# A change to a kernel

A Trainium2 kernel in raw Bass. Each change is traced through the code before it is run; then its result is given, and at the end why.

## The inputs

From the reference program:

~~~python
D_MODEL = 1024
BATCH = 1
SEQ = 256
DEPTH = 2
CTX_LEN = 256
GRID_W = 64
N_MIXERS = 2
N_LAYERS_A = (DEPTH + 1) // 2
N_LAYERS_B = DEPTH // 2
BRANCH_WIDTH = D_MODEL
DA_HEAD_DIM = 64
DA_HEADS = BRANCH_WIDTH // (2 * DA_HEAD_DIM)
DA_QK_WIDTH = DA_HEADS * 2 * DA_HEAD_DIM
DA_IN_WIDTH = 2 * DA_QK_WIDTH + 2 * BRANCH_WIDTH
GQ_HEAD_DIM = 128
GQ_HEADS = BRANCH_WIDTH // GQ_HEAD_DIM
GQ_KV_HEADS = 2
GQ_Q_WIDTH = GQ_HEADS * GQ_HEAD_DIM
GQ_KV_WIDTH = GQ_KV_HEADS * GQ_HEAD_DIM
GQ_IN_WIDTH = GQ_Q_WIDTH + 2 * GQ_KV_WIDTH + BRANCH_WIDTH
ROPE_THETA = 10000.0
Q_BLOCK = 128
NORM_EPS = 1e-6
DEPTH_2 = 1
CHUNK = 64
HEAD_DIM = 64
MIX_WIDTH = D_MODEL
A_WIDTH = MIX_WIDTH // 2
B_WIDTH = MIX_WIDTH - A_WIDTH
A_HEADS = A_WIDTH // HEAD_DIM
B_HEADS = B_WIDTH // HEAD_DIM
KV_LATENT = 128
IDX_HEADS = 4
IDX_DIM = 32
TOPK_MAX = 256
NUM_BUCKETS = 32
MAX_DISTANCE = 128
ROPE_BASE = 10000.0
RMS_EPS = 1e-6
GN_EPS = 1e-5
IN_WIDTH = sum(IN_SIZES)
_drawn_inputs = setup_inputs
def setup_inputs(seed=0):
    out = dict(first_inputs(seed))
    for name, value in second_inputs(seed + 1).items():
        if name != "x":
            out[name + "_2"] = value
    return out
def setup_inputs(seed=0):
    import zlib
    import numpy as np
    out = dict(_drawn_inputs(seed))
    spreads = {}
    factors = {'b_qk_g': 3.729,
     'q_norm_w_2': 8.0,
     'k_norm_w_2': 8.0,
     'kv_norm_w_2': 8.0,
     'rel_bias_2': 14.674,
     'ret_gn_w_2': 103.063,
     'ret_gn_b_2': 93.225,
     'norm2_w_2': 13.773}
    for name, (base, spread) in spreads.items():
        noise = np.random.default_rng([zlib.crc32(name.encode()), seed]).standard_normal(out[name].shape)
        drawn = base * np.exp(spread * noise) if base else spread * noise
        out[name] = __import__('jax').numpy.asarray(drawn.astype(out[name].dtype))
    for name, factor in factors.items():
        out[name] = (out[name] * factor).astype(out[name].dtype)
    return out
~~~

## The kernel

This version passes the check below. Parts that the changes do not touch are left out, as marked.

~~~python
import math
from contextlib import ExitStack
import concourse.bass as bass
from concourse import mybir
F32 = mybir.dt.float32
F32R = mybir.dt.float32r
ALU = mybir.AluOpType
ACTF = mybir.ActivationFunctionType
AX_X = mybir.AxisListType.X
P = 128
D = 1024
KT = D // P
XT = 2
NT = 4
COLS = 512
HALF_KT = 4
RING = 3
RAW = 6
# ... lines 19 to 29 left out
class Sequence:
    def __init__(self, moved):
        self.moved, self.count, self.last = moved, {}, None
    def note(self, ins, sem):
        self.count[sem.name] = self.count.get(sem.name, 0) + 1
        self.last = (sem, self.count[sem.name])
# ... lines 36 to 55 stand in the diff
            plan.append(("down", j - 1, 0))
    plan.append(("down", FFN_STEPS - 1, 0))
    return plan
GEMM_CHUNKS = {"ada0": 4, "in0": 8, "ada0g": 2, "ada1": 6, "out0": 2, "in1": 5, "out1": 2, "in2": 6, "out2": 2}
def gemm_tiles(stage, chunk):
    if stage.startswith("ada"):
        return [0]
    if stage in ("in0", "out0") or (stage, chunk) == ("in1", 2):
# ... lines 64 to 72 stand in the diff
    def put(name, bank):
        place[name] = (bank, len(order[bank]))
        order[bank].append(name)
    turn = [0]
    def gemm_unit(stage, c, t):
        put((stage, c, t), turn[0] % 2)
        turn[0] += 1
    def units(stage, chunks):
# ... lines 81 to 105 stand in the diff
    for p in range(NT * HEADS):
        put(("s0", p, 0), 2 + 2 * (p % 2))
        put(("s0", p, 1), 3 + 2 * (p % 2))
        put(("t0", p), 6)
        put(("pv0", p), 7)
# ... lines 111 to 120 stand in the diff
    to_feature("turn_o0", NT)
    units("out0", range(2))
    norm("norm1")
    units("in1", range(3))
# ... lines 125 to 130 stand in the diff
        put(("pv1", p), 7)
    units("in1", range(3, 5))
    to_feature("turn_o1", XT)
    units("out1", range(2))
    norm("norm2")
# ... lines 136 to 169 left out
def block_kernel(nc, a, out):
# ... lines 171 to 174 left out
    place = banks_plan()
    ctx = ExitStack()
    with ctx:
        def sb(name, shape, dt=F32):
            return ctx.enter_context(nc.sbuf_tensor(name, shape, dt))
        def sem(name):
            return ctx.enter_context(nc.semaphore(name))
        xs = sb("xs", [P, NT, D])
# ... lines 183 to 187 left out
        act_lo_f32 = sb("act_lo_as_f32", [P, NT * D])
# ... lines 189 to 195 left out
        sc = sb("sc", [P, 8, COLS])
# ... lines 197 to 221 left out
        gate1 = kT[:].rearrange("p h n -> p (h n)")[:, 3 * D:4 * D]
# ... lines 223 to 255 left out
        psum = ctx.enter_context(nc.psum_tensor("psum", [P, 8, COLS], F32))
# ... lines 257 to 263 left out
        s_v, s_a, s_g = sem("vector_seq"), sem("scalar_seq"), sem("pool_seq")
        s_cin, s_xin, s_par, s_par1, s_par2 = sem("consts_in"), sem("x_in"), sem("params_in"), sem("ada1_params_in"), sem("block2_in")
# ... lines 266 to 288 left out
        N_PAR, N_LATE = 3, 10
        mrow0g = gate0[:, 0, :]
# ... lines 291 to 297 stand in the diff
        ss_norm.update({("norm2", t): 8 + t for t in range(XT)})
        ss_norm.update({("norm3", t): 10 + t for t in range(XT)})
        ss_post = {("out0", t): 12 + 2 * t for t in range(NT)}
        ss_post.update({("out1", t): 20 + 2 * t for t in range(XT)})
        ss_lat, ss_ka = 24, 26
        def half_src(stage, c, h):
            rows = slice(h * HALF_KT * P, (h + 1) * HALF_KT * P)
# ... lines 305 to 340 left out
        for g, (stage, c, h) in enumerate(halves):
# ... lines 342 to 352 left out
        for n, (stage, c, h) in enumerate(loads):
# ... lines 354 to 356 left out
        for n, (stage, c, h) in enumerate(loads):
# ... lines 358 to 366 left out
        for stage, count in (("norm0", 8), ("turn_o0", 8), ("norm1", 8), ("turn_o1", 4), ("norm2", 8),
                             ("turn_o2", 4), ("norm3", 8), ("hidden", 2 * FFN_STEPS)):
# ... lines 369 to 371 left out
        norm_tiles = {"norm0": NT, "norm1": NT, "norm2": XT, "norm3": XT}
# ... lines 373 to 397 left out
        def _(sp):
            def load(dst, src, s):
                sp.dma_start(dst, src).then_inc(s, 16)
            def stream(n):
                if n >= RAW:
                    sp.wait_ge(*emptied[n - RAW])
                dst = raw_view(n)
                parts = half_src(*loads[n])
                if len(parts) == 1:
                    sp.dma_start(dst, parts[0]).then_inc(landed[n % RAW], 16)
# ... lines 408 to 413 stand in the diff
            load(vecs[32:40, :], a["norm1_w_2"].rearrange("l (k p) -> (l k) p", p=P), s_cin)
            load(vecs[40:48, :], a["norm2_w_2"].rearrange("l (k p) -> (l k) p", p=P), s_cin)
            load(vecs[48:96, :], a["ada_b"].rearrange("l (k p) -> (l k) p", p=P), s_cin)
            load(vecs[96:97, :], a["kv_norm_w_2"], s_cin)
            load(ident[:], a["k_ident"], s_cin)
            for c in ADA0_ORDER:
# ... lines 420 to 434 stand in the diff
                    load(gn_wb[:, 0, :], a["ret_gn_w_2"][0].partition_broadcast(P), s_par2)
                    load(gn_wb[:, 1, :], a["ret_gn_b_2"][0].partition_broadcast(P), s_par2)
                    load(onehot, a["k_onehot"], s_par2)
# ... lines 438 to 445 left out
            for t in range(XT):
                sp.wait_ge(s_outr, 2 * (t + 1))
                sp.dma_start(out[0, t * P:(t + 1) * P, :], xs[:, t, :]).then_inc(s_store, 16)
# ... lines 449 to 451 left out
        def bank_free(name):
            return free[place[name][0]]
        def finished(name):
            b, n = place[name]
            return full[b], n + 1
# ... lines 457 to 466 left out
        for stage, count in (("norm0", 8), ("turn_o0", 8), ("norm1", 8), ("turn_o1", 4), ("norm2", 8),
                             ("turn_o2", 4), ("norm3", 8), ("hidden", 2 * FFN_STEPS)):
# ... lines 469 to 492 left out
        def _(pe):
# ... lines 494 to 510 left out
            def gemm_unit(stage, c, t, parts=(0, 1)):
                name = (stage, c, t)
                o = begin(name) if parts[0] == 0 else psum[:, place[name][0], :]
                g0 = half_no[(stage, c, 0)]
                n = half_width(halves[g0])
                for h in parts:
                    pe.wait_ge(s_wlo, g0 + h + 1)
                    hi, lo = w_views(g0 + h)
                    for kk in range(HALF_KT):
                        k = h * HALF_KT + kk
                        act_ready(stage, c, t, k)
                        x_hi, x_lo = act_hi[:, k, tile_cols(t)], act_lo[:, k, tile_cols(t)]
                        pe.matmul(o[:, 0:n], x_hi, hi[:, kk, :], start=(k == 0), stop=False)
                        pe.matmul(o[:, 0:n], x_hi, lo[:, kk, :], start=False, stop=False)
                        mm = pe.matmul(o[:, 0:n], x_lo, hi[:, kk, :], start=False, stop=(k == KT - 1))
                    if h == 0 and t == (gemm_tiles(stage, c)[-1] if stage != "gu" else XT - 1):
                        mm.then_inc(s_wused, 1)
                if parts[-1] == 1:
                    mm.then_inc(bank_full(name), 1)
            def ada_half(stage, c, h):
                name = (stage, c, 0)
                o = psum[:, place[name][0], :] if h else begin(name)
                if stage == "ada0":
                    n = 2 * c + h
                    pe.wait_ge(ada0_landed[n], 16)
                    w = ada0_bufs[n]
                else:
                    n = load_no[(stage, c, h)]
                    pe.wait_ge(landed[n % RAW], landed_at[n])
                    w = raw_view(n)
                for kk in range(HALF_KT):
                    mm = pe.matmul(o[32 * kk:32 * kk + 32, :], cstat[:, h * HALF_KT + kk, :], w[:, kk, :],
                                   start=(h == 0), stop=(h == 1))
                if h:
                    mm.then_inc(bank_full(name), 1)
                elif stage != "ada0":
                    mm.then_inc(s_adaused, 1)
            def mod_columns(l, c):
                rows = mod_rows(l, c)
                pe.wait_ge(*moved((f"ada{l}", c, 0)))
                name = (f"mod{l}", c)
                o = begin(name)
                for blk in range(HALF_KT):
                    mm = pe.matmul(o[:, 2 * blk:2 * blk + 2], rows[:, blk * P:(blk + 1) * P], sel[:, :, 0],
                                   start=True, stop=True)
                mm.then_inc(bank_full(name), 1)
            def gate_row(l, s, c):
                rows = mod_rows(1, 4 + c) if l else mrow0g[:, c * COLS:(c + 1) * COLS]
                pe.wait_ge(*moved(("ada1", 4 + c, 0) if l else ("ada0g", c, 0)))
                name = (f"gate{l}", s, c)
                o = begin(name)
                pe.matmul(o, sel[:, s, :], rows,
                          start=True, stop=True).then_inc(bank_full(name), 1)
            def norm(stage, ks=range(KT)):
                for t in range(norm_tiles[stage]):
                    pe.wait_ge(s_xn, xn_base[stage] + t + 1)
                for k in ks:
                    o = begin((stage, k))
                    for t in range(norm_tiles[stage]):
                        mm = pe.transpose(o[:, tile_cols(t)], xn[:, t, k * P:(k + 1) * P], ident[:])
                    mm.then_inc(bank_full((stage, k)), 1)
# ... lines 572 to 596 left out
            def ada0(c):
                for h in range(2):
                    ada_half("ada0", c, h)
            ada0(0)
            ada0(2)
# ... lines 602 to 623 stand in the diff
            def scores0(p):
# ... lines 625 to 627 left out
                for s in range(2):
                    rows = slice(64 * s, 64 * s + 64)
                    o = begin(("s0", p, s))
                    pe.matmul(o[:, 0:n], qT[rows, h, tile_cols(t)], kT[rows, h, keys], start=True, stop=True).then_inc(bank_full(("s0", p, s)), 1)
# ... lines 632 to 646 left out
            def beside0(p):
# ... lines 648 to 657 stand in the diff
                turn_probs(("t0", p), sc[:, 4 + p % 2, :], NT if p < XT * HEADS else XT)
                if p:
                    beside0(p)
# ... lines 661 to 670 stand in the diff
                    to_feature("turn_o0", range(NT - 1, NT), zbuf)
                gemm_unit("out0", 0, t)
                if t == 0:
                    for c in range(2):
                        gate_row(0, 0, c)
# ... lines 676 to 678 left out
            norm("norm1")
            units = [(c, t) for c in range(3) for t in gemm_tiles("in1", c)]
            for n in range(len(units) + 2):
                if n < len(units):
# ... lines 683 to 688 stand in the diff
                t, h = divmod(p, HEADS)
# ... lines 690 to 731 left out
            for t in range(XT):
                for i in range(4):
                    rows = slice(32 * i, 32 * i + 32)
# ... lines 735 to 764 left out
            def ret_scores(h):
                rows = slice(64 * (h % 2), 64 * (h % 2) + 64)
# ... lines 767 to 783 left out
            def scores2(p):
                t, hp = divmod(p, 4)
                for e in range(2):
                    rows = slice(64 * e, 64 * e + 64)
# ... lines 788 to 854 left out
        def _(act):
            seq = Sequence(moved)
            done_halves = [0]
            def split_through(g):
                while done_halves[0] <= min(g, len(halves) - 1):
                    n = done_halves[0]
                    at, size = load_no[halves[n]], half_size(halves[n])
                    act.wait_ge(landed[at % RAW], landed_at[at])
                    if n >= RING:
                        act.wait_ge(*released[n - RING])
# ... lines 865 to 871 stand in the diff
                    if t == tiles[-1] and not before_norm:
# ... lines 873 to 879 stand in the diff
                    ins = act.activation(dst_junk, src, ACTF.Square)
                else:
# ... lines 882 to 892 stand in the diff
                        r = slice(0, XT * P)
                        seq.note(act.activation(sc[:, 4 + k % 4, r], psum[:, place[(stage, k)][0], r], ACTF.Identity,
# ... lines 895 to 904 stand in the diff
                for k in range(KT):
                    act.wait_ge(*finished((stage, k)))
                    seq.note(act.activation(act_hi[:, k, r], psum[:, place[(stage, k)][0], r], ACTF.Identity,
                                            scale=cols[:, c0 + k:c0 + k + 1], bias=zero[:]).then_inc(s_h, 1), s_h)
# ... lines 909 to 916 left out
            def move(dst, name, n=COLS, scale=1.0, wait_for=None):
                act.wait_ge(*finished(name))
                if wait_for:
                    act.wait_ge(*finished(wait_for))
                src = psum[:, place[name][0], 0:n]
                if len(dst.shape) == 3:
                    src = src.rearrange("p (k n) -> p k n", k=dst.shape[1])
                seq.freed(act.activation(dst, src, ACTF.Copy, scale=scale).then_inc(bank_free(name), 1), name)
# ... lines 925 to 935 stand in the diff
                           ss[:, t:t + 1])
# ... lines 937 to 950 stand in the diff
                _, c, t = name
                dst = (qT if c < 2 else kT)[:, 4 * (c % 2):4 * (c % 2) + 4, tile_cols(t)]
                move(dst, name, scale=0.125 if c < 2 else 1.0)
            def unit0(c, t):
# ... lines 955 to 964 stand in the diff
                run_chunk("in0", c, unit0)
            def exp0(p):
# ... lines 967 to 971 left out
                for s in range(2):
                    b = place[("s0", p, s)][0]
                    seq.freed(act.activation(sc[:, 2 * (p % 2) + s, 0:n], psum[:, b, 0:n], ACTF.Exp,
                                                 bias=nmax[:, p % 2, s:s + 1], accum_out=rsum[:, p % 2, s:s + 1]).then_inc(bank_free(("s0", p, s)), 1), ("s0", p, s))
            def out0(p):
                t, h = divmod(p, HEADS)
                move(qT[:, h, tile_cols(t)], ("pv0", p), n=P, scale=rinv[:, p % 2, 0:1])
            def beside0(p):
# ... lines 980 to 991 stand in the diff
            exp0(0)
            for p in range(NT * HEADS):
# ... lines 994 to 998 left out
                move(sc[:, 6 + p % 2, 0:n], ("t0", p), n=n, wait_for=("pv0", p - 2) if p >= 2 else None)
# ... lines 1000 to 1043 left out
            units1 = [(c, t) for c in range(3) for t in gemm_tiles("in1", c)]
# ... lines 1045 to 1051 left out
            def unit1(c, t):
# ... lines 1053 to 1058 left out
                if n >= 2:
                    act.wait_ge(s_powin, pow_at[("qk1", *units1[n - 2])][0] + 1)
                if c == 2:
# ... lines 1062 to 1069 stand in the diff
                act.wait_ge(s_mx, NT * HEADS + p + 1)
                if p >= 2:
                    act.wait_ge(*finished(("t1", p - 2)))
                b = place[("s1", p)][0]
                seq.freed(act.activation(sc[:, p % 2, :], psum[:, b, :], ACTF.Exp, bias=nmax[:, p % 2, 0:1],
                                             accum_out=rsum[:, p % 2, 0:1]).then_inc(bank_free(("s1", p)), 1), ("s1", p))
            exp1(0)
            z_units1 = [(c, t) for c in (3, 4) for t in range(XT)]
            for p in range(XT * HEADS):
# ... lines 1079 to 1082 left out
                move(sc[:, 6 + p % 2, :], ("t1", p), wait_for=("pv1", p - 2) if p >= 2 else None)
# ... lines 1084 to 1198 left out
        def _(pool):
# ... lines 1200 to 1242 left out
            for t in range(XT):
                pool.wait_ge(s_mark, t + 1)
                seq.note(pool.tensor_tensor(biasm[:, t], biasm[:, t], taken[:, t, :].unsqueeze(1).broadcast_to((P, HEADS, 256)),
                                            ALU.add).then_inc(s_masked, 1), s_masked)
            powers_through(("norm3", XT - 1))
        @block.vector
        def _(dve):
            seq = Sequence(moved)
            done_halves = [0]
            def split_through(g):
                while done_halves[0] <= min(g, len(halves) - 1):
                    n = done_halves[0]
                    r = slice(0, half_size(halves[n]))
                    dve.wait_ge(s_whi, n + 1)
                    at = load_no[halves[n]] % RAW
# ... lines 1258 to 1264 stand in the diff
                    if t == tiles[-1] and not before_norm:
# ... lines 1266 to 1272 stand in the diff
            def mean_power(key, sums, width, scale, eps=EPS):
                i, n, w = pow_at[key]
                assert i == seq.count.get(s_powin.name, 0) and w == width, key
                seq.note(dve.tensor_scalar(ms[:, n:n + w], sums, scale, eps, ALU.mult, ALU.add).then_inc(s_powin, 1), s_powin)
# ... lines 1277 to 1282 left out
            def norm_in(stage):
                tiles = norm_tiles[stage]
                for t in range(tiles):
                    squares((stage, t))
                    n0 = ss_norm[(stage, t)]
                    mean_power((stage, t), ss[:, n0:n0 + 1], 1, 1.0 / D)
# ... lines 1289 to 1306 stand in the diff
                    dve.wait_ge(s_h, h_base[stage] + k + 1)
                    seq.freed(dve.scalar_tensor_tensor(out=act_lo[:, k, r], in0=psum[:, place[(stage, k)][0], r],
                                                       scalar=cols[:, c0 + k:c0 + k + 1], in1=act_hi[:, k, r].bitcast(F32),
                                                       op0=ALU.mult, op1=ALU.subtract).then_inc(bank_free((stage, k)), 1), (stage, k))
            def to_feature(stage, tiles):
                dve.wait_ge(*finished(last_unit(before_act[stage])))
                for t in (range(tiles) if isinstance(tiles, int) else tiles):
                    for h in range(2):
# ... lines 1315 to 1318 left out
                        seq.freed(dve.tensor_tensor(act_lo[:, r, tile_cols(t)], ps,
                                                        act_hi[:, r, tile_cols(t)].bitcast(F32), ALU.subtract).then_inc(bank_free(name), 1), name)
# ... lines 1321 to 1351 left out
            for s in range(2):
                seq.note(dve.tensor_copy(cstat[:, :, 16 * s:16 * s + 16], cols[:, 8 * s:8 * s + 8].unsqueeze(2).broadcast_to((P, KT, 16)))
                         .then_inc(s_cst if s else s_v, 1), s_cst if s else s_v)
# ... lines 1355 to 1358 left out
            seq.note(dve.tensor_tensor(prod, pairs[:, :, 0, :], pairs[:, :, 1, :], ALU.mult).then_inc(s_v, 1), s_v)
            dve.wait_ge(*seq.last)
            seq.note(dve.tensor_reduce(lam_s[:, 0:2], prod, AX_X, ALU.add).then_inc(s_lamin, 1), s_lamin)
            def mod_sums(l, c):
                nm = (f"mod{l}", c)
                w, k0 = c // 2, HALF_KT * (c % 2)
                r = slice(k0, k0 + HALF_KT)
                dve.wait_ge(*finished(nm))
                ps = psum[:, place[nm][0], 0:8].rearrange("p (k s) -> p k s", s=2)
                b0 = C_ADAB + 24 * l + HALF_KT * c
                b = cols[:, b0:b0 + HALF_KT].unsqueeze(2).broadcast_to((P, HALF_KT, 2))
                seq.freed(dve.tensor_tensor(mod[:, l, 1 - w, r], ps, b, ALU.add).then_inc(bank_free(nm), 1), nm)
                if w:
                    dve.wait_ge(*seq.last)
                    g0 = C_PRE + 8 * l + k0
# ... lines 1374 to 1393 stand in the diff
                if c < 4:
                    dve.wait_ge(*finished(name))
                    ps = psum[:, place[name][0], :]
                    rot_free(("turn0", c, t))
                    if t < XT:
                        rope(ps, (rope_a[:, 0, t, :], rope_a[:, 1, t, :]), 8, 32, rot_buf(("turn0", c, t)), name)
# ... lines 1400 to 1407 stand in the diff
                n = NT * P if p < XT * HEADS else XT * P
                dve.wait_ge(*finished(("s0", p, 0)))
# ... lines 1410 to 1412 left out
            def comb0(p):
# ... lines 1414 to 1419 left out
                seq.note(dve.reciprocal(r[:, 0:2], rsum[:, p % 2, :]).then_inc(s_v, 1), s_v)
                dve.wait_ge(*seq.last)
                seq.note(dve.scalar_tensor_tensor(out=r[:, 2:3], in0=r[:, 1:2], scalar=neg_lambda,
                                                   in1=rsum[:, p % 2, 0:1], op0=ALU.mult, op1=ALU.mult).then_inc(s_v, 1), s_v)
# ... lines 1424 to 1426 left out
                seq.note(dve.scalar_tensor_tensor(out=sc[:, 4 + p % 2, 0:n], in0=sc[:, 2 * (p % 2) + 1, 0:n],
                                                   scalar=r[:, 2:3], in1=sc[:, 2 * (p % 2), 0:n],
                                                   op0=ALU.mult, op1=ALU.add).then_inc(s_comb, 1), s_comb)
            def gate_z(dst, name):
                dve.wait_ge(s_tanh, n_tanh[0] + 1)
                n_tanh[0] += 1
                seq.freed(dve.scalar_tensor_tensor(out=dst, in0=dst, scalar=1.0, in1=psum[:, place[name][0], :],
                                                       op0=ALU.add, op1=ALU.mult).then_inc(bank_free(name), 1), name)
            n_tanh = [0]
            def sub_mean(t):
# ... lines 1437 to 1439 left out
                seq.note(dve.tensor_reduce(ss[:, n0:n0 + 8], src, AX_X, ALU.add).then_inc(s_v, 1), s_v)
# ... lines 1441 to 1445 left out
            for p in range(NT * HEADS):
                comb0(p)
                if p + 1 < NT * HEADS:
# ... lines 1449 to 1476 stand in the diff
                    dve.wait_ge(*finished(("gate0", 0, c)))
# ... lines 1478 to 1484 stand in the diff
                        seq.note(dve.tensor_tensor(gate0[:, s, r], sc[:, 2 * c + s, :], gate0[:, 1, r], ALU.mult).then_inc(s_v, 1), s_v)
            gates0()
            def post_mean(l, t):
# ... lines 1488 to 1490 left out
                seq.note(dve.tensor_tensor(y_tok[:, t, 0:COLS], y_tok[:, t, 0:COLS], gate[:, 0:COLS], ALU.mult).then_inc(s_v, 1), s_v)
# ... lines 1492 to 1494 left out
                seq.note(dve.tensor_tensor(ss[:, n0:n0 + 1], ss[:, n0:n0 + 1], ss[:, n0 + 1:n0 + 2], ALU.add).then_inc(s_v, 1), s_v)
                dve.wait_ge(*seq.last)
                mean_power((f"post{l}", t), ss[:, n0:n0 + 1], 1, 1.0 / D)
                seq.freed(dve.tensor_tensor(y_tok[:, t, COLS:D], psum[:, place[name][0], :], gate[:, COLS:D],
                                            ALU.mult).then_inc(bank_free(name), 1), name)
            def residual(l, t):
                dve.wait_ge(*seq.last)
                seq.note(dve.scalar_tensor_tensor(out=xs[:, t, :], in0=y_tok[:, t, :], scalar=rs((f"post{l}", t)),
                                                   in1=xs[:, t, :], op0=ALU.mult, op1=ALU.add).then_inc(s_res, 1), s_res)
# ... lines 1504 to 1531 left out
            units1 = [(c, t) for c in range(3) for t in gemm_tiles("in1", c)]
            unit_no = {u: n for n, u in enumerate(units1)}
            def unit1(c, t):
# ... lines 1535 to 1540 left out
                seq.note(dve.tensor_reduce(ss[:, n0:n0 + w], sc[:, 5 + n % 2, 0:w * P].rearrange("p (h d) -> p h d", d=P),
                                            AX_X, ALU.add).then_inc(s_v, 1), s_v)
# ... lines 1543 to 1547 left out
                for h in range(w):
# ... lines 1549 to 1551 left out
                    if h == w - 1:
                        seq.freed(ins.then_inc(bank_free(name), 1), name)
                    else:
                        seq.note(ins.then_inc(s_v, 1), s_v)
                if t < XT:
# ... lines 1557 to 1564 stand in the diff
                if p >= 2:
                    dve.wait_ge(*moved(("s1", p - 2)))
                seq.note(dve.tensor_reduce(nmax[:, p % 2, 0:1], psum[:, b, :], AX_X, ALU.max, negate=True).then_inc(s_mx, 1), s_mx)
            def out1(p):
                t, h = divmod(p, HEADS)
                dve.wait_ge(*finished(("pv1", p)))
                seq.freed(dve.tensor_scalar(qT[:, h, tile_cols(t)], psum[:, 7, 0:P], rinv[:, p % 2, 0:1], None,
                                                ALU.mult).then_inc(bank_free(("pv1", p)), 1), ("pv1", p))
            z_units1 = [(c, t) for c in (3, 4) for t in range(XT)]
            dve.wait_ge(*seq.last)
            max1(0)
            for p in range(XT * HEADS):
                if p + 1 < XT * HEADS:
                    max1(p + 1)
                dve.wait_ge(*moved(("s1", p)))
                dve.wait_ge(*seq.last)
                seq.note(dve.reciprocal(rinv[:, p % 2, 0:1], rsum[:, p % 2, 0:1]).then_inc(s_rinv, 1), s_rinv)
                if p:
# ... lines 1583 to 1837 left out
def _constants():
# ... lines 1839 to 1846 left out
    rows, cols = tok // 64, tok % 64
# ... lines 1848 to 1888 left out
~~~

## The check

Each version is built for the chip and then run in the instruction-level simulator with its race detector on. The run must end, and the outputs must be finite and agree with the reference within bounds. A version can fail by a data race, a semaphore race, a deadlock, NaN or inf, wrong values, a read of memory that it has not written, or a refusal by the build. The simulator fills memory that was never written with NaN and refuses most reads of bytes that still belong to an earlier tile.

## Change 1, to the kernel above

~~~diff
--- before.py
+++ after.py
@@ -36,20 +36,24 @@
     def freed(self, ins, name):
         self.last = self.moved(name)
 ADA0_ORDER = [0, 2, 1, 3]
-BESIDE_IN0 = {1: ("ada0g", 0), 2: ("ada0g", 1), 3: ("ada1", 0), 4: ("ada1", 1)}
+BESIDE_IN0 = {(0, 3): ("ada0g", 0), (1, 1): ("ada0g", 1)}
+BESIDE_IN0.update({(2 + c, 1): ("ada1", c) for c in range(4)})
+BESIDE_IN1 = {(0, 0): 4, (1, 1): 5}
+GATE_IN1 = {(1, 0): 0, (2, 1): 1}
 def loads_plan():
     def both(stage, c):
         return [(stage, c, h) for h in range(2)]
     plan = []
     for c in range(8):
         plan += both("in0", c)
-        if c in BESIDE_IN0:
-            plan += both(*BESIDE_IN0[c])
-    for c in range(2, 6):
-        plan += both("ada1", c)
+        for t in range(NT):
+            if (c, t) in BESIDE_IN0:
+                plan += both(*BESIDE_IN0[(c, t)])
     for stage, chunks in (("out0", 2), ("in1", 5), ("out1", 2), ("in2", 6), ("out2", 2)):
         for c in range(chunks):
             plan += both(stage, c)
+            if stage == "in1" and c < 2:
+                plan += both("ada1", 4 + c)
     for j in range(FFN_STEPS):
         plan += [("gu", j, 0), ("gu", j, 1)]
         if j > 0:
@@ -64,9 +68,8 @@
         return [0, 1, 2, 3]
     return [0, 1]
 BESIDE_ATTENTION0 = dict(enumerate(("in0", c, t, part) for c in (6, 7) for t in range(NT) for part in range(2)))
-BESIDE_ATTENTION0.update({17 + 2 * n: ("ada1", 2 + n // 2, 0, n % 2) for n in range(8)})
 SUB_AT = [18, 20, 26]
-SPLITS_BESIDE0 = [7, 24, 27, 29]
+SPLITS_BESIDE0 = [7, 24, 27]
 def banks_plan():
     order = {b: [] for b in range(8)}
     place = {}
@@ -81,25 +84,33 @@
         for c in chunks:
             for t in gemm_tiles(stage, c):
                 gemm_unit(stage, c, t)
-    def norm(stage):
-        for k in range(KT):
+    def norm(stage, ks=range(KT)):
+        for k in ks:
             put((stage, k), 2 + k % 4)
     def to_feature(stage, tiles):
         for t in range(tiles):
             for h in range(2):
                 put((stage, t, h), 2 + (2 * t + h) % 4)
     put(("cols",), 7)
-    units("ada0", ADA0_ORDER)
-    for n, c in enumerate(ADA0_ORDER):
-        put(("mod0", c), 6 + n % 2)
-    norm("norm0")
+    for n, c in enumerate(ADA0_ORDER[0:2]):
+        put(("ada0", c, 0), n)
+        put(("mod0", c), 6 + n)
+    norm("norm0", range(HALF_KT))
+    for n, c in enumerate(ADA0_ORDER[2:4]):
+        put(("ada0", c, 0), 4 + n)
+        put(("mod0", c), 4 + n)
+    norm("norm0", range(HALF_KT, KT))
+    for t in range(NT):
+        put(("in0", 0, t), [0, 1, 6, 7][t])
     for c in range(6):
         for t in range(NT):
-            gemm_unit("in0", c, t)
-            if t == 1 and c in BESIDE_IN0:
-                gemm_unit(*BESIDE_IN0[c], 0)
-                if BESIDE_IN0[c][0] == "ada1":
-                    put(("mod1", BESIDE_IN0[c][1]), 6 + BESIDE_IN0[c][1])
+            if c:
+                gemm_unit("in0", c, t)
+            if (c, t) in BESIDE_IN0:
+                stage, part = BESIDE_IN0[(c, t)]
+                put((stage, part, 0), 6 + c % 2)
+                if stage == "ada1":
+                    put(("mod1", part), 7 - c % 2)
     for c in range(4):
         for t in range(NT):
             put(("turn0", c, t), 2 + t)
@@ -111,10 +122,6 @@
     for stage, c, t, part in BESIDE_ATTENTION0.values():
         if part:
             gemm_unit(stage, c, t)
-    put(("mod1", 2), 6)
-    put(("mod1", 3), 7)
-    put(("gate1", 0, 0), 7)
-    put(("gate1", 0, 1), 6)
     for c in range(2):
         for s in range(2):
             put(("gate0", s, c), 6 + s)
@@ -125,6 +132,9 @@
     for c in range(3):
         for t in gemm_tiles("in1", c):
             put(("turn1", c, t), 2 + t)
+    for c in range(2):
+        put(("ada1", 4 + c, 0), 6 + c)
+        put(("gate1", 0, c), 6 + c)
     for p in range(XT * HEADS):
         put(("s1", p), 2 + p % 2)
         put(("t1", p), 6)
@@ -291,7 +301,7 @@
         def mod_rows(l, c):
             if l == 0:
                 return mrow[:, c * COLS:(c + 1) * COLS]
-            return sc[:, 5 + c, :] if c < 2 else act_lo_f32[:, (c - 2) * COLS:(c - 1) * COLS]
+            return sc[:, 5 + c % 2, :] if c < HALF_KT else mrow0g[:, (c - 4) * COLS:(c - 3) * COLS]
         k_flat = kT[:].rearrange("p h n -> p (h n)")
         ss_norm = {("norm0", t): t for t in range(NT)}
         ss_norm.update({("norm1", t): 4 + t for t in range(NT)})
@@ -408,6 +418,8 @@
                 else:
                     for i, part in enumerate(parts):
                         sp.dma_start(dst[:, :, i * FFN_COLS:(i + 1) * FFN_COLS], part).then_inc(landed[n % RAW], 16)
+            for t in range(XT):
+                load(xs[:, t, :], a["x"][0, t * P:(t + 1) * P, :], s_xin)
             load(silu_t[0:8, 0, :], a["c"].rearrange("a (k p) -> (a k) p", p=P), s_cin)
             load(silu_t[8:16, 0, :], a["c_ctx"].rearrange("(k p) -> k p", p=P), s_cin)
             load(vecs[16:32, :], a["pre_g"].rearrange("l (k p) -> (l k) p", p=P), s_cin)
@@ -420,15 +432,19 @@
                 for h in range(2):
                     n = 2 * c + h
                     sp.dma_start(ada0_bufs[n], half_src("ada0", c, h)[0]).then_inc(ada0_landed[n], 16)
-            for n in range(RAW):
+                if c == ADA0_ORDER[0]:
+                    stream(0)
+                elif c == ADA0_ORDER[2]:
+                    stream(1)
+            for n in range(2, RAW):
                 stream(n)
             for n in range(RAW, len(loads)):
                 if loads[n] == ("out0", 1, 0):
                     b, at = place[("s0", NT * HEADS - 1, 1)]
                     sp.wait_ge(full[b], at + 1)
-                    load(k_flat[:, 0:D], a["ada_b"][1, 2 * D:3 * D].partition_broadcast(P), s_par1)
-                    load(k_flat[:, D:2 * D], a["post_g"][1].partition_broadcast(P), s_par1)
-                    load(k_flat[:, 2 * D:3 * D], a["ada_b"][0, 2 * D:3 * D].partition_broadcast(P), s_par1)
+                    load(k_flat[:, 0:D], a["ada_b"][0, 2 * D:3 * D].partition_broadcast(P), s_par1)
+                    load(k_flat[:, D:2 * D], a["ada_b"][1, 2 * D:3 * D].partition_broadcast(P), s_par1)
+                    load(k_flat[:, 2 * D:3 * D], a["post_g"][1].partition_broadcast(P), s_par1)
                 if loads[n] == ("in2", 2, 0):
                     sp.wait_ge(s_xn, xn_base["norm2"] + XT)
                     load(decay, a["k_decay"], s_par2)
@@ -602,22 +618,27 @@
             pe.wait_ge(s_par, 16 * N_PAR)
             mod_columns(0, 0)
             mod_columns(0, 2)
-            norm("norm0", range(4))
+            norm("norm0", range(HALF_KT))
+            gemm_unit("in0", 0, 0, parts=(0,))
             ada0(1)
-            norm("norm0", range(4, KT))
+            gemm_unit("in0", 0, 1, parts=(0,))
+            gemm_unit("in0", 0, 2, parts=(0,))
+            ada0(3)
             mod_columns(0, 1)
-            ada0(3)
+            norm("norm0", range(4, 6))
             mod_columns(0, 3)
+            gemm_unit("in0", 0, 3, parts=(0,))
+            norm("norm0", range(6, KT))
             units = [(c, t) for c in range(6) for t in range(NT)]
             for n, (c, t) in enumerate(units):
-                gemm_unit("in0", c, t)
+                gemm_unit("in0", c, t, parts=(0, 1) if c else (1,))
                 if 2 <= n < 2 + 4 * NT:
                     turn(("turn0", *units[n - 2]))
-                if t == 1 and c in BESIDE_IN0:
+                if (c, t) in BESIDE_IN0:
                     for h in range(2):
-                        ada_half(*BESIDE_IN0[c], h)
-                if t == 3 and c in BESIDE_IN0 and BESIDE_IN0[c][0] == "ada1":
-                    mod_columns(1, BESIDE_IN0[c][1])
+                        ada_half(*BESIDE_IN0[(c, t)], h)
+                if t == 3 and c >= 2:
+                    mod_columns(1, c - 2)
             for c in range(4):
                 for t in range(NT):
                     pe.wait_ge(*moved(("turn0", c, t)))
@@ -648,10 +669,7 @@
                 if p not in BESIDE_ATTENTION0:
                     return
                 stage, c, t, part = BESIDE_ATTENTION0[p]
-                if stage == "in0":
-                    gemm_unit(stage, c, t, parts=(part,))
-                else:
-                    ada_half(stage, c, part)
+                gemm_unit(stage, c, t, parts=(part,))
             beside0(0)
             for p in range(NT * HEADS):
                 pe.wait_ge(s_comb, p + 1)
@@ -661,10 +679,6 @@
                 if p + 2 < NT * HEADS:
                     scores0(p + 2)
                 values0(p)
-            mod_columns(1, 2)
-            mod_columns(1, 3)
-            gate_row(1, 0, 0)
-            gate_row(1, 0, 1)
             to_feature("turn_o0", range(NT - 1), zbuf)
             for t in range(NT):
                 if t == NT - 1:
@@ -683,6 +697,11 @@
                     gemm_unit("in1", *units[n])
                 if n >= 2:
                     turn(("turn1", *units[n - 2]), 4 if units[n - 2][0] < 2 else 2)
+                if n < len(units) and units[n] in BESIDE_IN1:
+                    for h in range(2):
+                        ada_half("ada1", BESIDE_IN1[units[n]], h)
+                if n < len(units) and units[n] in GATE_IN1:
+                    gate_row(1, 0, GATE_IN1[units[n]])
             for c, t in units:
                 pe.wait_ge(*moved(("turn1", c, t)))
             def scores1(p):
@@ -865,7 +884,7 @@
                     seq.note(act.activation(w_hi[:, n % RING, 0:size], raw[:, at % RAW, 0:size],
                                              ACTF.Copy).then_inc(s_whi, 1), s_whi)
                     done_halves[0] += 1
-            def run_chunk(stage, c, unit, before_norm=False):
+            def run_chunk(stage, c, unit, before_norm=False, ahead=4):
                 g0 = half_no[(stage, c, 0)]
                 tiles = gemm_tiles(stage, c)
                 for t in tiles:
@@ -873,7 +892,7 @@
                         split_through(g0 + 3)
                     unit(c, t)
                 if not before_norm:
-                    split_through(g0 + 4)
+                    split_through(g0 + ahead)
             def square_sum(name, src, dst_junk, accum=None):
                 act.wait_ge(*seq.last)
                 if accum is None:
@@ -882,11 +901,11 @@
                     ins = act.activation(dst_junk, src, ACTF.Square, accum_out=accum)
                 assert seq.count.get(s_sq.name, 0) == sq_no[name], name
                 seq.note(ins.then_inc(s_sq, 1), s_sq)
-            def norm_modulated(stage, l, between=lambda k: None):
-                for k in range(KT + 2):
-                    if k in (0, HALF_KT):
+            def norm_modulated(stage, l, k0=0, k1=KT):
+                for k in range(k0, k1 + 2):
+                    if k in (0, HALF_KT) and k < k1:
                         act.wait_ge(s_mod, 2 * l + 1 + k // HALF_KT)
-                    if k < KT:
+                    if k < k1:
                         act.wait_ge(*finished((stage, k)))
                         if k >= 4:
                             act.wait_ge(s_act, act_base[stage] + k - 3)
@@ -895,10 +914,9 @@
                                                 scale=mod[:, l, 0, k, 0:1], bias=mod[:, l, 1, k, 0:1]).then_inc(s_modx, 1), s_modx)
                     if k == 2 and before_act[stage]:
                         act.wait_ge(*finished(last_unit(before_act[stage])))
-                    if k >= 2:
+                    if k >= k0 + 2:
                         act.wait_ge(*moved((stage, k - 2)))
                         seq.note(act.activation(act_hi[:, k - 2, :], sc[:, 4 + (k - 2) % 4, :], ACTF.Copy).then_inc(s_h, 1), s_h)
-                    between(k)
             def norm(stage):
                 act.wait_ge(*finished(last_unit(before_act[stage])))
                 c0, r = NORM_COLS[stage], slice(0, XT * P)
@@ -925,11 +943,10 @@
             def tanh_half(dst, name, n=COLS):
                 act.wait_ge(*finished(name))
                 seq.note(act.activation(dst, psum[:, place[name][0], 0:n], ACTF.Tanh, scale=0.5).then_inc(s_tanh, 1), s_tanh)
+            for t in range(XT):
+                act.dma_start(xs[:, XT + t, :], a["ctx"][0, t * P:(t + 1) * P, :]).then_inc(s_xin, 16)
             act.wait_ge(s_cin, 16 * N_CIN)
             seq.note(act.activation(silu_t[:, 1, :], silu_t[:, 0, :], ACTF.Tanh, scale=0.5).then_inc(s_silu, 1), s_silu)
-            for t in range(XT):
-                act.dma_start(xs[:, t, :], a["x"][0, t * P:(t + 1) * P, :]).then_inc(s_xin, 16)
-                act.dma_start(xs[:, XT + t, :], a["ctx"][0, t * P:(t + 1) * P, :]).then_inc(s_xin, 16)
             act.wait_ge(s_xin, 16 * NT)
             for t in range(NT):
                 square_sum(("norm0", t), xs[:, t, :], sc[:, 2 * (t % 2):2 * (t % 2) + 2, :].rearrange("p a n -> p (a n)"),
@@ -937,14 +954,13 @@
             act.wait_ge(s_lamin, 1)
             seq.note(act.activation(lam_s[:, 2:4], lam_s[:, 0:2], ACTF.Exp).then_inc(s_lamout, 1), s_lamout)
             move(mod_rows(0, 0), ("ada0", 0, 0))
+            split_through(0)
             move(mod_rows(0, 2), ("ada0", 2, 0))
-            def beside_norm0(k):
-                if k == 3:
-                    move(mod_rows(0, 1), ("ada0", 1, 0))
-                    move(mod_rows(0, 3), ("ada0", 3, 0))
-                elif k == 5:
-                    split_through(0)
-            norm_modulated("norm0", 0, beside_norm0)
+            norm_modulated("norm0", 0, 0, HALF_KT)
+            split_through(1)
+            move(mod_rows(0, 1), ("ada0", 1, 0))
+            move(mod_rows(0, 3), ("ada0", 3, 0))
+            norm_modulated("norm0", 0, HALF_KT, KT)
             split_through(2)
             turned = [("turn0", c, t) for c in range(4) for t in range(NT)]
             def move_turned(name):
@@ -955,10 +971,13 @@
                 n = c * NT + t
                 if 2 <= n < 2 + len(turned):
                     move_turned(turned[n - 2])
-                if t == 2 and c in BESIDE_IN0:
-                    stage, part = BESIDE_IN0[c]
-                    rows = mrow0g[:, part * COLS:(part + 1) * COLS] if stage == "ada0g" else mod_rows(1, part)
-                    move(rows, (stage, part, 0))
+                before = (c, t - 1) if t else (c - 1, NT - 1)
+                if before in BESIDE_IN0:
+                    stage, part = BESIDE_IN0[before]
+                    if stage == "ada0g":
+                        move(mrow0g[:, part * COLS:(part + 1) * COLS], (stage, part, 0))
+                    else:
+                        move(mod_rows(1, part), (stage, part, 0), wait_for=("mod1", part - 2) if part >= 2 else None)
                 if c in (4, 5):
                     move(vbuf[:, t, (c - 4) * COLS:(c - 3) * COLS], ("in0", c, t))
             for c in range(6):
@@ -980,12 +999,8 @@
                 if p not in BESIDE_ATTENTION0:
                     return
                 stage, c, t, part = BESIDE_ATTENTION0[p]
-                if part == 0:
-                    return
-                if stage == "in0":
+                if part == 1:
                     tanh_half(zbuf[:, t, (c - 6) * COLS:(c - 5) * COLS], (stage, c, t))
-                else:
-                    move(mod_rows(1, c), (stage, c, t))
             def sub_squares(t):
                 square_sum(("sub", t), qT[:, :, tile_cols(t)], squares0[:, t] if t < NT - 1 else
                            sc[:, 0:2, :].rearrange("p a (h d) -> p (a h) d", d=P))
@@ -1062,8 +1077,11 @@
                     seq.note(act.activation(vbuf[:, t, 0:256], ps[:, 256:512], ACTF.Copy).then_inc(s_a, 1), s_a)
                 w = 4 if c < 2 else 2
                 square_sum(("qk1", c, t), ps[:, 0:w * P], sc[:, 5 + n % 2, 0:w * P])
+                if n and units1[n - 1] in BESIDE_IN1:
+                    part = BESIDE_IN1[units1[n - 1]]
+                    move(mod_rows(1, part), ("ada1", part, 0))
             for c in range(3):
-                run_chunk("in1", c, unit1)
+                run_chunk("in1", c, unit1, ahead=4 if c else 3)
             for u in units1[-2:]:
                 move_turned1(("turn1", *u))
             def exp1(p):
@@ -1258,7 +1276,7 @@
                     seq.note(dve.tensor_tensor(w_lo[:, at, r], raw[:, at, r],
                                                 w_hi[:, n % RING, r].bitcast(F32), ALU.subtract).then_inc(s_wlo, 1), s_wlo)
                     done_halves[0] += 1
-            def run_chunk(stage, c, unit, before_norm=False):
+            def run_chunk(stage, c, unit, before_norm=False, ahead=4):
                 g0 = half_no[(stage, c, 0)]
                 tiles = gemm_tiles(stage, c)
                 for t in tiles:
@@ -1266,7 +1284,7 @@
                         split_through(g0 + 3)
                     unit(c, t)
                 if not before_norm:
-                    split_through(g0 + 4)
+                    split_through(g0 + ahead)
             def free_bank(name):
                 dve.wait_ge(*seq.last)
                 seq.freed(dve.tensor_copy(ss[0:1, 255:256], psum[0:1, place[name][0], 0:1]).then_inc(bank_free(name), 1), name)
@@ -1289,18 +1307,17 @@
                 for t in range(tiles):
                     assert seq.count.get(s_xn.name, 0) == xn_base[stage] + t
                     seq.note(dve.tensor_scalar(xn[:, t, :], xs[:, t, :], rs((stage, t)), None, ALU.mult).then_inc(s_xn, 1), s_xn)
-            def norm_lo_modulated(stage, l, between=lambda k: None):
-                for k in range(KT + 2):
-                    if k < KT:
+            def norm_lo_modulated(stage, l, k0=0, k1=KT):
+                for k in range(k0, k1 + 2):
+                    if k < k1:
                         dve.wait_ge(s_modx, act_base[stage] + k + 1)
                         r = slice(XT * P, NT * P)
                         seq.freed(dve.tensor_scalar(sc[:, 4 + k % 4, r], psum[:, place[(stage, k)][0], r], mod[:, l, 0, k, 1:2],
                                                     mod[:, l, 1, k, 1:2], ALU.mult, ALU.add).then_inc(bank_free((stage, k)), 1), (stage, k))
-                    if k >= 2:
+                    if k >= k0 + 2:
                         dve.wait_ge(s_h, h_base[stage] + k - 1)
                         seq.note(dve.tensor_tensor(act_lo[:, k - 2, :], sc[:, 4 + (k - 2) % 4, :], act_hi[:, k - 2, :].bitcast(F32),
                                                     ALU.subtract).then_inc(s_act, 1), s_act)
-                    between(k)
             def norm_lo(stage):
                 c0, r = NORM_COLS[stage], slice(0, XT * P)
                 for k in range(KT):
@@ -1374,20 +1391,20 @@
                     g = cols[:, g0:g0 + HALF_KT].unsqueeze(2).broadcast_to((P, HALF_KT, 2))
                     seq.note(dve.scalar_tensor_tensor(out=mod[:, l, 0, r], in0=mod[:, l, 0, r], scalar=1.0, in1=g,
                                                        op0=ALU.add, op1=ALU.mult).then_inc(s_mod, 1), s_mod)
+            split_through(0)
             mod_sums(0, 0)
             mod_sums(0, 2)
             dve.wait_ge(s_lamout, 1)
             neg_lambda = lam_s[:, 4:5]
             seq.note(dve.tensor_scalar(neg_lambda, lam_s[:, 3:4], LAMBDA_INIT, lam_s[:, 2:3], ALU.subtract,
                                         ALU.subtract).then_inc(s_v, 1), s_v)
-            def beside_norm0(k):
-                if k == 3:
-                    mod_sums(0, 1)
-                    mod_sums(0, 3)
-                elif k == 5:
-                    split_through(0)
             dve.wait_ge(*seq.last)
-            norm_lo_modulated("norm0", 0, beside_norm0)
+            norm_lo_modulated("norm0", 0, 0, HALF_KT)
+            split_through(1)
+            mod_sums(0, 1)
+            mod_sums(0, 3)
+            dve.wait_ge(*seq.last)
+            norm_lo_modulated("norm0", 0, HALF_KT, KT)
             split_through(2)
             def unit0(c, t):
                 name = ("in0", c, t)
@@ -1400,8 +1417,8 @@
                     else:
                         seq.note(dve.tensor_copy(rot_buf(("turn0", c, t)), ps).then_inc(s_rot, 1), s_rot)
                         free_bank(name)
-                if t == 3 and c in BESIDE_IN0 and BESIDE_IN0[c][0] == "ada1":
-                    mod_sums(1, BESIDE_IN0[c][1])
+                if t == 3 and c >= 2:
+                    mod_sums(1, c - 2)
             for c in range(6):
                 run_chunk("in0", c, unit0)
             def max0(p):
@@ -1449,28 +1466,28 @@
                     max0(p + 1)
                 if p - 2 in BESIDE_ATTENTION0:
                     stage, c, t, part = BESIDE_ATTENTION0[p - 2]
-                    if stage == "in0" and part == 1:
+                    if part == 1:
                         gate_z(zbuf[:, t, (c - 6) * COLS:(c - 5) * COLS], (stage, c, t))
                 if p - 1 in SPLITS_BESIDE0:
                     split_through(done_halves[0])
                 if p - 1 in SUB_AT:
                     sub_mean(SUB_AT.index(p - 1))
             sub_mean(NT - 1)
-            mod_sums(1, 2)
-            mod_sums(1, 3)
-            dve.wait_ge(*finished(("gate1", 0, 1)))
             to_feature("turn_o0", range(NT - 1))
             dve.wait_ge(s_og, NT)
             z = zbuf[:, NT - 1, :].rearrange("p (h d) -> p h d", d=P)
             seq.count[s_tok.name] = NT - 1
             seq.note(dve.tensor_tensor(z, qT[:, :, tile_cols(NT - 1)], z, ALU.mult).then_inc(s_tok, 1), s_tok)
             dve.wait_ge(s_par1, 48)
-            for c in range(2):
+            def gates1(c):
                 nm = ("gate1", 0, c)
                 r = slice(c * COLS, (c + 1) * COLS)
-                seq.freed(dve.tensor_tensor(gate1[:, r], psum[:, place[nm][0], :], k_flat[:, r], ALU.add).then_inc(bank_free(nm), 1), nm)
-                dve.wait_ge(*seq.last)
-                seq.note(dve.tensor_tensor(gate1[:, r], gate1[:, r], k_flat[:, D + c * COLS:D + (c + 1) * COLS], ALU.mult).then_inc(s_v, 1), s_v)
+                dve.wait_ge(*finished(nm))
+                seq.freed(dve.tensor_tensor(gate1[:, r], psum[:, place[nm][0], :], k_flat[:, D + c * COLS:D + (c + 1) * COLS],
+                                            ALU.add).then_inc(bank_free(nm), 1), nm)
+                dve.wait_ge(*seq.last)
+                seq.note(dve.tensor_tensor(gate1[:, r], gate1[:, r], k_flat[:, 2 * D + c * COLS:2 * D + (c + 1) * COLS], ALU.mult)
+                         .then_inc(s_v, 1), s_v)
             def gates0():
                 for c in range(2):
                     r = slice(c * COLS, (c + 1) * COLS)
@@ -1478,7 +1495,7 @@
                     dve.wait_ge(*finished(("gate0", 1, c)))
                     for s in range(2):
                         nm = ("gate0", s, c)
-                        seq.freed(dve.tensor_tensor(sc[:, 2 * c + s, :], psum[:, place[nm][0], :], k_flat[:, 2 * D + c * COLS:2 * D + (c + 1) * COLS],
+                        seq.freed(dve.tensor_tensor(sc[:, 2 * c + s, :], psum[:, place[nm][0], :], k_flat[:, r],
                                                     ALU.add).then_inc(bank_free(nm), 1), nm)
                     for s in range(2):
                         dve.wait_ge(*seq.last)
@@ -1557,8 +1574,10 @@
                     rope(sc[:, 7, :], (rope_b[:, 0, t, :], rope_b[:, 1, t, :]), w, 64, rot_buf(nm))
                 else:
                     seq.note(dve.memset(ss[0:1, 255:256], 0.0).then_inc(s_rot, 1), s_rot)
+                if n and units1[n - 1] in GATE_IN1:
+                    gates1(GATE_IN1[units1[n - 1]])
             for c in range(3):
-                run_chunk("in1", c, unit1)
+                run_chunk("in1", c, unit1, ahead=4 if c else 3)
             def max1(p):
                 dve.wait_ge(*finished(("s1", p)))
                 b = place[("s1", p)][0]
~~~

### Trace

1. Hunks in order.
- Plan constants: `BESIDE_IN0` keyed by (c, t), `BESIDE_IN1`, `GATE_IN1`. `loads_plan` moves ada1 chunks 0-3 beside in0 and 4-5 behind in1 chunks 0 and 1.
- `BESIDE_ATTENTION0` loses its ada1 entries. `SPLITS_BESIDE0` loses 29.
- `banks_plan`: ada0 in banks 0, 1, 4, 5; mod0 in 6, 7, 4, 5; in0 chunk 0 in 0, 1, 6, 7; ada0g/ada1/mod1 in 6/7; ada1 4-5 and gate1 in 6/7.
- `mod_rows(1, c)`: `sc[:, 5 + c % 2]` for c<4, else `mrow0g`.
- SP: x loads first, streams 0 and 1 early, `k_flat` thirds permuted.
- PE: norm0, ada0 and first halves of in0 chunk 0 interleaved; ada1 and gate rows in new places.
- ACT/DVE: `ahead`, norm0 in two calls, earlier splits, ada1 moves, `gates1` inside in1.

2. Prologue, PE against banks. Bank 4 holds norm0 k=2, ada0 1, mod0 1, norm0 k=6. Bank 5 holds k=3, ada0 3, mod0 3, k=7. PE issues norm 0-3, part 0 of (0,0), ada0(1), part 0 of (0,1) and (0,2), ada0(3), mod 1, norm 4-5, mod 3, part 0 of (0,3), norm 6-7. Per bank this is the order of `put`. Bank 6 holds mod0 0 then in0 (0,2); bank 7 holds mod0 2 then (0,3). No order is inverted.

3. Can the prologue lock? PE part 0 of (0,0) wants `s_wlo` 1 and act for k=0..3. ACT moves ada0 0, then `split_through(0)`, needing stream 0, which SP issues after ada0 chunk 0 without a wait. DVE starts with `split_through(0)`, then `mod_sums` 0 and 2, then norm k=0..3. ACT's first norm needs `s_mod` 1, from `mod_sums(0, 2)`. Then ACT splits 1 and moves ada0 1 and 3. PE reaches ada0(3) with banks 0, 1 and 6 freed by those moves and by `mod_sums(0, 0)`. DVE's `mod_sums` 1 and 3 raise `s_mod` to 2, which ACT's second call awaits at k=4. It flows.

4. Split norm. First call, k=0..5: `k < k1` stops the scaling at 3, and k=4, 5 finish indices 2, 3. Second call, k=4..9: `k >= k0 + 2` finishes 4..7. `s_h` and `s_act` reach 8 once each. Slot `4 + k % 4` at k=4 waits `s_act` 1, its previous reader. DVE's read of its own `mod` is covered by the added `dve.wait_ge(*seq.last)`.

5. Open accumulation. The four in0 chunk 0 groups sit half-done in banks 0, 1, 6, 7. The Trainium skill's PSUM page says `first_mm` clears bits over its own bank and quadrants. No other start touches those banks until part 1: `begin` of ada0g 0 (bank 6) comes after (0,3) and waits for (0,2) to be freed. Sums survive.

6. Early split against `ada0_bufs`. `w_hi` and `w_lo` for halves 0 and 1 are now written before PE has read the buffers of chunks 1 and 3; earlier this came after their moves. Where `ada0_bufs` lies is left out. The raw ring cannot overlap it, since streams 0-5 already ran with no wait. For `w_hi`, and for `act_hi` slices 2 and 3, the deciding lines are not printed. This stays an open risk.

7. Stream ring, RAW=6. Loads: in0 0 at 0,1; ada0g 0 at 2,3; in0 1 at 4,5; ada0g 1 at 6,7; in0 2 at 8,9; ada1 0 at 10,11; ending ada1 3 at 22,23, in0 6 at 24,25. After chunk 0, ACT splits half 4 = load 8, needing load 2 emptied: ada0g 0 h=0, which PE runs after (0,3) once DVE frees (0,2); DVE did that before its own split. Middle: after chunk 2, half 8 = load 16 needs load 10, used by PE at (2,1). Last: after chunk 5, half 14 = load 26 needs load 20, in0 5 h=0. No cycle.

8. ada1 rows in `sc`. Part 2 overwrites row 5 at ACT unit (4,2), with `wait_for=("mod1", 0)`, finished by PE at (2,3). Part 3 reuses row 6 after mod1 1. Bank order for 6: ada1 0, mod1 1, ada1 2, mod1 3; for 7: mod1 0, ada1 1, mod1 2, ada1 3. PE issues them so. Is row 6 read late by mod 3 while ACT writes t0 there? The move waits on t0, in bank 6 behind mod1 3. Row 5 is next written by `comb0(1)`, after DVE waited for mod1 2. Closed. Row 5 already served chunk 3 beside rope, and row 6 served chunk 4, where rope no longer runs; `rot_buf` is not printed, so chunks 2 and 3 are only likely to match.

9. Splits in attention. Halves 0-14 are done after in0; p-1 = 7, 24, 27 give 15, 16, 17, which cover out0 chunk 0. Half 18 is left to out0's code, unprinted in part; `split_through(g)` takes an absolute index, so a lower start is absorbed if `run_chunk` is used.

10. Removed DVE wait on gate1. Its rows lived in `act_lo_f32`, which `to_feature` overwrites. Rows 2-5 no longer live there, so nothing needs it.

11. in1 units: (0,0),(0,1),(1,0),(1,1),(2,0)..(2,3). PE runs ada1 4 at n=0, gate 0 at n=2, ada1 5 at n=3, gate 1 at n=5. ACT moves at n=1 and n=4. DVE runs `gates1` at n=3 and n=6. Each consumer trails its producer. Bank 6: ada1 4, gate1 0, then t1; bank 7 likewise, then pv1.

12. in1 ring from L: in1 0 at L, L+1; ada1 4 at L+2, L+3; in1 1 at L+4, L+5; ada1 5 at L+6, L+7; in1 2 at L+8, L+9; in1 3 at L+10, L+11. ACT before (1,1) splits through g+5 = L+9: raw needs ada1 4 h=1, done at n=0; `w_hi` needs half g+2 released, PE part 0 of n=3. That needs `s_wlo` g+3 and bank n=1 free, both already supplied, and at n=2 the gate's wait on ACT's n=1 move. Before (2,3), g+7 needs PE n=7 part 0; PE at n=5 waits for ACT's n=4 move, which comes before that split. No cycle.

13. `mrow0g` reuse. It is `gate0[:, 0, :]`, read by DVE in block 0's output scaling. ACT overwrites it after ada1 4 finishes, behind in1 (0,0), which needs norm1 and hence the residuals. Ordered.

14. `k_flat`. `gates0` reads 0:D with `ada_b[0]`; `gates1` reads D:2D as `ada_b[1]` and 2D:3D as `post_g[1]`, matching the three loads under `s_par1` 48. Two key heads of 512 columns occupy 0:D if stored from head 0, read-out by then; `gate1` at 3D:4D is outside. Values agree. `cstat` must now live until in1; its allocation is not printed.

15. x loads on two queues share `s_xin`, but the wait is for the full 16*NT = 64, so no partial count is trusted.

16. Weighing: no printed line fails. The riskiest new access is the ada1 move into `sc` rows 5/6, closed by `wait_for=("mod1", part - 2)`. Residual risk is a hidden overlap of `ada0_bufs` with `w_hi`, or of `cstat`, which would be a data race. The forecast is a pass.

Verdict before the run: it passes the check (chance of passing: 75 in 100).

### Result

The version passed the check. It also gave the right result on a Trainium2 chip.

## Why change 1 passed

A near version deadlocked:

~~~text
DeadlockException: Deadlock detected!
simulate(): machine quiescent with 18 timeline(s) still parked — deadlock:
  core 0 I-153: parked on SemWait { wait: SyncWait { sync_type: semaphore, id: 116, ant_name: Some("w_first_half_used"), wait_mode: sem_ge_imm, wait_value: Some(13), wait_reg: None }, receive_overhead_ns: 0 }
  core 0 I-2494: parked on SemWait { wait: SyncWait { sync_type: semaphore, id: 126, ant_name: Some("bank0_free"), wait_mode: sem_ge_imm, wait_value: Some(23), wait_reg: None }, receive_overhead_ns: 12 }
[cut]
~~~

From that version to this one (the hunks that bear on the fault; 8 others are left out):

~~~diff
--- before.py
+++ after.py
@@ -39,5 +39,6 @@
 BESIDE_IN0 = {(0, 3): ("ada0g", 0), (1, 1): ("ada0g", 1)}
 BESIDE_IN0.update({(2 + c, 1): ("ada1", c) for c in range(4)})
-BESIDE_IN1 = {(2, 0): 4, (2, 1): 5}
+BESIDE_IN1 = {(0, 0): 4, (1, 1): 5}
+GATE_IN1 = {(1, 0): 0, (2, 1): 1}
 def loads_plan():
     def both(stage, c):
@@ -52,6 +53,6 @@
         for c in range(chunks):
             plan += both(stage, c)
-            if (stage, c) == ("in1", 2):
-                plan += both("ada1", 4) + both("ada1", 5)
+            if stage == "in1" and c < 2:
+                plan += both("ada1", 4 + c)
     for j in range(FFN_STEPS):
         plan += [("gu", j, 0), ("gu", j, 1)]
~~~

The easiest break was the weight ring in in1. At the end of chunk 1 both `run_chunk` copies call `split_through(g0 + 4)`, which needs the first half of in1 chunk 3.

With L as in1's first load, the near version's plan is in1 0, 1, 2 at L to L+5, both ada1 chunks at L+6 to L+9, and in1 3 at L+10. With `RAW` = 6, `sp.wait_ge(*emptied[n - RAW])` makes L+10 wait for L+4, the first half of in1 2. `w_first_half_used` counts 8 for in0, 2 for out0, then 11, 12, 13 for in1 0, 1, 2. The parked 13 is thus PE's part 0 of (2,3). `bank0_free` 23 is the wait before (2,2), for (2,0) to be freed. That freeing sits in DVE's program after the blocked split. I-153 is likely SP and I-2494 likely PE; the message names neither, and `emptied` is not printed.

Here `plan += both("ada1", 4 + c)` under `stage == "in1" and c < 2` still puts in1 3 at L+10, but L+4 is in1 1, used by (1,1), before the split's dependants. `BESIDE_IN1` empties the ada1 loads at (0,0) and (1,1). The rule comes from the code: a split must not need a slot whose reader waits behind it.

The trace in hindsight. The forecast was right. One clause of step 3 is false as worded: the moves of ada0 1 and 3 free banks 4 and 5, and the move of ada0 3 comes after `ada0(3)`; banks 0 and 1 are freed by the moves of ada0 0 and 2, so the conclusion stands. The other steps hold. Step 12 came nearest to the fault: its load positions recount, including in1 3 at L+10, and so do its `w_hi` waits at g+5 and g+7. It skipped the split that hung the near version, g+6 at the end of chunk 1, which needs L+10 and so L+4; its "No cycle" rested on two other places. Step 16 named the `sc` rows as the riskiest access, not the ring. Steps 6, 8 and 14 leaned on left-out lines (`ada0_bufs`, `rot_buf`, `cstat`); the passing check shows no race there in the simulator, and the chip run gave the right result. Whether `ahead=3` is needed was not run.

To carry over. When loads are inserted into a ring that split-ahead code consumes, recount for every split, end-of-chunk ones included, which load sits `RAW` earlier and whether its reader waits on work placed after that split.
